# A change to a kernel

A Trainium2 kernel in raw Bass. Each change is traced through the code before it is run; then its result is given, and at the end why.

## The inputs

From the reference program:

~~~python
D_MODEL = 1024
BATCH = 1
SEQ = 512
DEPTH = 1
HEAD_DIM = 64
ATTN_SCALE = HEAD_DIM ** -0.5
QBLK = 128
A_HEADS = 8
A_LATENT = 128
IDX_HEADS = 8
IDX_DIM = 64
IDX_SCALE = (IDX_HEADS * IDX_DIM) ** -0.5
TOPK_MAX = 256
B_HEADS = 4
C_GROUPS = ((128, 1), (512, 4), (2048, 16))
C_HEADS_PER_GROUP = 4
C_HEADS = C_HEADS_PER_GROUP * len(C_GROUPS)
N_BUCKETS = 32
MAX_DISTANCE = 2048
N_BIAS_HEADS = A_HEADS + B_HEADS + C_HEADS
D_FF = -(-8 * D_MODEL // (3 * 256)) * 256
N_BRANCH = 3
IN_SPLITS = (A_HEADS * HEAD_DIM, A_LATENT, IDX_HEADS * IDX_DIM, IDX_DIM, IDX_HEADS,
             B_HEADS * 2 * HEAD_DIM, B_HEADS * 2 * HEAD_DIM, B_HEADS * 2 * HEAD_DIM,
             C_HEADS * HEAD_DIM, C_HEADS * HEAD_DIM, C_HEADS * HEAD_DIM,
             D_MODEL, D_MODEL, D_MODEL)
IN_WIDTH = sum(IN_SPLITS)
EPS = 1e-6
kernel_name = 'hybrid_dsa_diff_dilated_gated_block'
_drawn_inputs = setup_inputs
def setup_inputs(seed: int = 0) -> dict:
    key = jax.random.key(seed)
    ks = jax.random.split(key, 24)
    f32 = jnp.float32
    nrm = lambda k, shape, s: jax.random.normal(k, shape, f32) * s
    gain = lambda k, shape: 1.0 + 0.02 * jax.random.normal(k, shape, f32)
    L, D = DEPTH, D_MODEL
    return {
        'x': nrm(ks[0], (BATCH, SEQ, D), 1.0),
        'c': nrm(ks[1], (BATCH, D), 1.0),
        'w_ada': nrm(ks[2], (L, D, 6 * D), D ** -0.5),
        'b_ada': nrm(ks[3], (L, 6 * D), 0.02),
        'g_norm1': gain(ks[4], (L, D)),
        'w_in': nrm(ks[5], (L, D, IN_WIDTH), D ** -0.5),
        'w_uk': nrm(ks[6], (L, A_HEADS, HEAD_DIM, A_LATENT), HEAD_DIM ** -0.5),
        'w_uv': nrm(ks[7], (L, A_HEADS, A_LATENT, HEAD_DIM), A_LATENT ** -0.5),
        'g_kv': gain(ks[8], (L, A_LATENT)),
        'lam_q1': nrm(ks[9], (L, HEAD_DIM), 0.1),
        'lam_k1': nrm(ks[10], (L, HEAD_DIM), 0.1),
        'lam_q2': nrm(ks[11], (L, HEAD_DIM), 0.1),
        'lam_k2': nrm(ks[12], (L, HEAD_DIM), 0.1),
        'g_subln': gain(ks[13], (L, 2 * HEAD_DIM)),
        'w_branch_a': nrm(ks[14], (L, A_HEADS * HEAD_DIM, D), (A_HEADS * HEAD_DIM) ** -0.5),
        'w_branch_b': nrm(ks[15], (L, B_HEADS * 2 * HEAD_DIM, D), (B_HEADS * 2 * HEAD_DIM) ** -0.5),
        'w_branch_c': nrm(ks[16], (L, C_HEADS_PER_GROUP * HEAD_DIM, D), (C_HEADS_PER_GROUP * HEAD_DIM) ** -0.5),
        'w_out': nrm(ks[17], (L, D, D), D ** -0.5),
        'g_norm2': gain(ks[18], (L, D)),
        'w_gate_up': nrm(ks[19], (L, D, 2 * D_FF), D ** -0.5),
        'w_down': nrm(ks[20], (L, D_FF, D), D_FF ** -0.5),
        'rel_bias': nrm(ks[21], (N_BUCKETS, N_BIAS_HEADS), 0.5),
        'g_final': gain(ks[22], (D,)),
    }
def setup_inputs(seed=0):
    import zlib
    import numpy as np
    out = dict(_drawn_inputs(seed))
    spreads = {}
    factors = {'g_norm1': 4.097,
     'g_kv': 8.0,
     'lam_q1': 22.987,
     'lam_k1': 34.566,
     'lam_k2': 40.128,
     'g_subln': 28.778,
     'g_norm2': 4.641,
     'g_final': 8.138,
     'lam_q2': 8.0}
    for name, (base, spread) in spreads.items():
        noise = np.random.default_rng([zlib.crc32(name.encode()), seed]).standard_normal(out[name].shape)
        drawn = base * np.exp(spread * noise) if base else spread * noise
        out[name] = __import__('jax').numpy.asarray(drawn.astype(out[name].dtype))
    for name, factor in factors.items():
        out[name] = (out[name] * factor).astype(out[name].dtype)
    return out
~~~

## The kernel

This version passes the check below. Parts that the changes do not touch are left out, as marked.

~~~python
from contextlib import ExitStack
import concourse.bass as bass
from concourse import mybir
F32 = mybir.dt.float32
F32R = mybir.dt.float32r
ALU = mybir.AluOpType
ACT = mybir.ActivationFunctionType
P = 128
D = 1024
S = 512
KT = D // P
NBLK = S // P
DH = 64
A_H, B_H, C_H = 8, 4, 4
DFF = 2816
FT = DFF // P
CW = 256
TOPK = 128
EPS = 1e-6
ATTN_SCALE = DH ** -0.5
IDX_SCALE = (8 * 64) ** -0.5
LAM_INIT = 0.8 - 0.6
BIG = 1e30
UNSEEN = -3.0e38
TAKEN = -3.4e38
COL_AQ, COL_AKV, COL_IQ, COL_IKW = 0, 512, 640, 1152
COL_BQ, COL_BK, COL_BV = 1224, 1736, 2248
COL_CQ, COL_CK, COL_CV = 2760, 3528, 4296
COL_Z = 5064
W_AB, W_C0, W_C1 = 640, 384, 256
FL_AB = 0
FL_C0 = FL_AB + 12 * W_AB
FL_C1 = FL_C0 + 4 * W_C0
FL_C2 = FL_C1 + 4 * W_C1
FL_W = FL_C2 + 4 * W_C1
ROW_AB, ROW_C0, ROW_C1, ROW_C2, ROW_W = 0, 640, 1024, 1280, 1536
CH_A, CH_CQK, CH_CV, CH_BQK, CH_BV, CH_Z, CH_OUT, CH_GU, CH_DN, CH_END = 0, 6, 12, 14, 18, 20, 40, 43, 65, 77
TL_A, TL_CQK, TL_CV, TL_ATT = 0, 14, 26, 30
MIX_C1, MIX_A, MIX_B, N_MIX = 16, 32, 64, 80
N_STEP = 88
FIRST_KTS = (range(0, 5), range(5, 8))
# ... lines 42 to 48 stand in the diff
        return v - 2 if v % 2 else v - 3
    return min(v - 2, N_MIX - 1)
def multiplied_upto(v):
    if v < MIX_B:
        return v - 4 if v % 2 else v - 3
    return min(v - 3, N_MIX - 1)
def steps_begun_at(v):
    if v < MIX_B:
        return () if v % 2 else (v, v + 1)
    return (v,) if v < N_MIX else ()
def transposes_at(v):
    return range(max(transposed_upto(v - 1) + 1, 0), transposed_upto(v) + 1)
def products_at(v):
# ... lines 62 to 67 stand in the diff
    return v // 4 if v < MIX_A else v % 4
def width_of(v):
    if v < MIX_C1:
        return P if v < 4 else 2 * P
    if v < MIX_A:
        return 2 * P
    return P * (v % 4 + 1)
def index_steps(t):
    return range(4 * (t - 7), 4 * (t - 7) + 4) if t < 10 else range(12 + 3 * (t - 10), 15 + 3 * (t - 10))
def qlat_at(v):
    return {30: (0,), 34: (1,), 37: (2, 3), 45: (4, 5), 53: (6, 7)}.get(v, ())
def uv_after(p):
    return {37: 0, 41: 1, 45: 2, 50: 3, 54: 4, 58: 5, 62: 6, 64: 7}.get(p)
def ob_at(v):
    return (v - 73) // 4 if 73 <= v <= 85 and (v - 73) % 4 == 0 else None
def dense_at(v):
    if v < MIX_B + 2 and v % 2:
        return None
    if v < MIX_A:
        return ("bqk", v // 4), range(2 * (v % 4), 2 * (v % 4) + 4)
    n, part = divmod(v - MIX_A - 2, 4)
    if 0 <= n < 8:
        return ("bv", n), range(2 * part, 2 * part + 4)
    for n, v0 in enumerate(Z_STEPS):
        if v0 <= v < v0 + 3:
            return ("z", n), (range(0, 3), range(3, 6), range(6, 8))[v - v0]
    return None
def dense_ending_at(v):
    d = dense_at(v)
    return d[0] if d is not None and KT - 1 in d[1] else None
def chunk_starting_at(v):
# ... lines 99 to 105 stand in the diff
    for v in range(N_STEP):
        if len(qlat_at(v)) == 1:
            names.append(("qlat", qlat_at(v)[0]))
        if dense_at(v) is not None and 0 in dense_at(v)[1]:
            names.append(dense_at(v)[0])
        for p in products_at(v):
            if uv_after(p) is not None:
                names.append(("uv", uv_after(p)))
        if len(qlat_at(v)) == 2:
            names += [("qlat", h) for h in qlat_at(v)]
        if v in OC_STEPS:
            names.append(("oc", OC_STEPS.index(v)))
        if ob_at(v) is not None:
            names.append(("ob", ob_at(v)))
    return {n: TL_ATT + t for t, n in enumerate(names)}
ATT_TILE = attention_tiles()
TL_Z = TL_ATT + len(ATT_TILE)
TL_OUT = TL_Z + 42
def tile_z(g):
    return TL_Z + 6 + 12 * (g - 1) if g else TL_Z
def chunk_z(g):
    return CH_Z + 5 * g
TL_GU = TL_OUT
HW = D // 2
QW = HW // 2
DN_KTS = ((0, 4), (4, 8), (8, 12), (12, 16), (16, 20), (20, 22), (20, 22), (0, 4), (4, 8), (8, 12), (12, 16), (16, 20))
assert TL_Z % 2 == 0
def use(n, i=0, per=0):
    assert per % 2 == 0
    return n % 2, n // 2 + (per // 2) * i
def hybrid_block(nc, a, out):
    ctx = ExitStack()
    def place(name, at_kb, shape, dt=F32):
        return nc.alloc_sbuf_tensor_at(name, shape, dt, offset=16512 + int(at_kb * 1024))
    def sem(name):
        return ctx.enter_context(nc.semaphore(name))
    with ctx:
        h_hi = place("h_hi", 0, [P, KT, S], F32R)
        h_lo = place("h_lo", 16, [P, KT, S], F32R)
        w_raw = [place(f"w_raw{s}", 32 + 8 * s, [P, KT, CW]) for s in range(2)]
        w_hi = [place(f"w_hi{s}", 48 + 8 * s, [P, KT, CW], F32R) for s in range(2)]
        w_lo = [place(f"w_lo{s}", 64 + 8 * s, [P, KT, CW], F32R) for s in range(2)]
        ident = place("ident", 80, [P, P])
        ones = place("ones", 80.5, [P, P])
        gkv = place("gkv", 81, [P, P])
        cst = place("cst", 81.5, [P, 768])
        R = 84.5
        x_nat = place("x_nat", R + 33, [P, NBLK, D])
        junk = [place(f"junk{b}", R + 49 + 4 * b, [P, D]) for b in range(2)]
        prow = place("prow", R + 57, [P, P])
# ... lines 156 to 158 left out
        lamv = place("lamv", R + 71.5, [P, 4, DH])
        lamj = place("lamj", R + 73, [P, 2, DH])
# ... lines 161 to 178 left out
        bqk = place("bqk", R + 69, [P, 8, S])
# ... lines 180 to 200 left out
        w_uv = place("w_uv_sb", R + 121.25, [P, A_H, DH])
# ... lines 202 to 256 left out
        s_ps = [bank("s_ps0"), bank("s_ps1")]
# ... lines 258 to 260 left out
        query_ps = [tile_ps[0], tile_ps[1], s_ps[0], s_ps[1]]
# ... lines 262 to 264 left out
        first_ps = [t_ps[0], t_ps[1], s_ps[0], s_ps[1]]
# ... lines 266 to 339 left out
        tab_in = [sem("tab_in0"), sem("tab_in1")]
        scores_made = sem("scores_made")
# ... lines 342 to 397 left out
        def out_bank(b, half_):
            return [[s_ps[0], s_ps[1], o_ps[0], o_ps[1]], [t_ps[1], tile_ps[0], tile_ps[1], s_ps[0]]][half_][b]
        def xt_bank(kt):
            return [s_ps[0], s_ps[1], t_ps[0], t_ps[1]][kt % 4]
        def product_bank(t):
            n = t - TL_Z
            return {0: s_ps[0], 1: s_ps[1], 4: t_ps[0], 5: t_ps[1]}.get(n, tile_ps[t % 2])
# ... lines 405 to 407 left out
        def nl_of(k):
            if k < MIX_B:
                return nl[k % NL_RING], (k - NL_RING if k >= NL_RING else None)
            j = k - MIX_B
# ... lines 412 to 414 left out
            return b, (MIX_B - 7 + j if j < 7 else mix_of(k - NLB_RING))
        def table_of(v):
# ... lines 417 to 419 left out
            if v < MIX_A:
# ... lines 421 to 423 left out
        def cols(c0, n):
            return w_in[:, c0:c0 + n].rearrange("(k p) n -> p k n", p=P)
        @block.sync
        def _(sp):
            n_loaded = [0, 0]
            def load(n, parts):
# ... lines 430 to 432 left out
                for kt, c0, src in parts:
                    sp.dma_start(w_raw[s][:, 0:kt, c0:c0 + src.shape[2]], src).then_inc(w_loaded[s], 16)
# ... lines 435 to 454 left out
            with sp.Fori(0, 3) as i:
                for j, c0 in enumerate((COL_CQ, COL_CK)):
                    s, k = use(CH_CQK + j, i, 2)
                    sp.wait_ge(w_split[s], k)
                    sp.dma_start(w_raw[s][:], w_in[:, bass.ds(c0 + i * CW, CW)].rearrange("(k p) n -> p k n", p=P)) \
# ... lines 460 to 475 left out
            with sp.Fori(0, 2) as i:
                for j, c0 in enumerate((COL_BQ, COL_BK)):
                    s, k = use(CH_BQK + j, i, 2)
                    sp.wait_ge(w_split[s], k)
                    sp.dma_start(w_raw[s][:], w_in[:, bass.ds(c0 + i * CW, CW)].rearrange("(k p) n -> p k n", p=P)) \
# ... lines 481 to 484 left out
            for n in range(A_H + B_H):
                if n < 2:
                    sp.wait_ge(shifted, MIX_C1)
                elif n - 2 < A_H:
                    sp.wait_ge(shifted, MIX_A + 4 * (n - 1))
                else:
                    sp.wait_ge(shifted, MIX_B + 8 * (n - 1 - A_H))
# ... lines 492 to 572 left out
        def _(pool):
# ... lines 574 to 599 left out
            for j, n in enumerate(("lam_q1", "lam_k1", "lam_q2", "lam_k2")):
                pool.dma_start(lamv[:, j, :], a[n].to_broadcast([P, DH])).then_inc(small_in, 16)
            pool.dma_start(gkv[:], a["g_kv"].to_broadcast([P, P])).then_inc(small_in, 16)
            pool.wait_ge(brow_out, 3)
            for r0, n, c0, w, f0 in ((0, 12, ROW_AB, W_AB, FL_AB), (12, 4, ROW_C0, W_C0, FL_C0),
                                     (16, 4, ROW_C1, W_C1, FL_C1), (20, 4, ROW_C2, W_C1, FL_C2)):
                pool.dma_start(row_dram[0, f0:f0 + n * w].rearrange("(n w) -> n w", w=w), brow[r0:r0 + n, c0:c0 + w]) \
# ... lines 607 to 613 left out
            def mask_table(v):
                h, i = divmod(v - MIX_A, 4)
# ... lines 616 to 621 left out
                pool.wait_ge(shifted, max(v - 1, MIX_A))
                pool.tensor_tensor(tm[v % 2][:, 0:w], table_of(v), score[:, off:off + w], ALU.add) \
                    .then_inc(masked, 1)
            for v in range(MIX_A - 1, MIX_B + 16 + 1):
                if MIX_A <= v + 1 < MIX_B:
                    mask_table(v + 1)
                if MIX_A <= v - 1 < MIX_B:
                    pool.wait_ge(recip_made, v - MIX_A)
                    b = nl_of(v - 1)[0][:, 0:width_of(v - 1)]
                    pool.tensor_scalar(b, b, recip[:, v - 1:v], 1.0, ALU.mult, ALU.mult).then_inc(normed, 1)
                if MIX_B <= v - 1 < N_MIX:
                    k = subs_of(v - 1)[1]
                    pool.wait_ge(recip_made, v - MIX_A)
# ... lines 635 to 671 left out
        def _(pe):
# ... lines 673 to 676 left out
            def tile_start(t, i=0, per=0):
# ... lines 678 to 680 left out
                elif t >= 2:
# ... lines 682 to 713 left out
            pe.transpose(s_ps[0][:, 0:81], prow[0:81, :], ident[0:81, 0:81]).then_inc(pe0, 1)
            pe.wait_ge(oh_in, 32)
            for j in range(3):
                pe.matmul([t_ps[0], t_ps[1], s_ps[1]][j][0:24, :], relb[:, :], onehot[:, j * S:(j + 1) * S],
# ... lines 718 to 818 left out
            def index_scores(n):
# ... lines 820 to 822 left out
                ps = [s_ps[0], s_ps[1], t_ps[0], t_ps[1]][n % 4]
                pe.matmul(ps[:, 0:P * (i + 1)], iq_split[:, h, i * P:(i + 1) * P],
                          ik_hi[:, 0:P * (i + 1)], start=True, stop=False)
                pe.matmul(ps[:, 0:P * (i + 1)], iq_split[:, h, i * P:(i + 1) * P],
# ... lines 827 to 830 left out
            for r in range(NBLK):
                mm = pe.transpose(o_ps[0][:, 8 * r:8 * r + 8], iw_T[64:72, r * P:(r + 1) * P], ident[64:72, 64:72])
            mm.then_inc(akv_t, 1)
            wait_tile_out(pe, 4)
            for r in range(NBLK):
                mm = pe.transpose(o_ps[1][:, r * P:(r + 1) * P], akv_T[:, r * P:(r + 1) * P], ident[:])
            mm.then_inc(akv_t, 1)
            for t in (7, 8, 9):
                if t == 8:
                    s = chunk_ready(4)
                for q, n in enumerate(index_steps(t)):
                    project(s, t, h_hi, h_lo, straight[2 * q:2 * q + 2], t % 2 * P, first=q == 0, last=q == 3)
                    index_scores(n)
            s = chunk_ready(5)
            for r in range(NBLK):
                b = tile_start(10 + r)
                for q, n in enumerate(index_steps(10 + r)):
                    for kt in (range(0, 3), range(3, 6), range(6, 8))[q]:
                        hh, hl = h_hi[:, kt, r * P:(r + 1) * P], h_lo[:, kt, r * P:(r + 1) * P]
                        pe.matmul(tile_ps[b][:, 0:CW], hh, w_hi[s][:, kt, :], start=kt == 0, stop=False)
                        pe.matmul(tile_ps[b][:, 0:CW], hh, w_lo[s][:, kt, :], start=False, stop=False)
                        mm = pe.matmul(tile_ps[b][:, 0:CW], hl, w_hi[s][:, kt, :], start=False, stop=kt == KT - 1)
                    if q == 2:
                        mm.then_inc(tile_made[b], 1)
                    index_scores(n)
            pe.wait_ge(kv_norm, 1)
            for r in range(NBLK):
                mm = pe.transpose(o_ps[1][:, r * P:(r + 1) * P], kv_nat[:, r, :], ident[:])
            mm.then_inc(kvt_made, 1)
            with pe.Fori(0, 3) as i:
                for j in range(2):
                    project_two(CH_CQK + j, TL_CQK + 2 * j, i, 2, 4)
            def turn_values(m):
                wait_tile_out(pe, TL_CV + m)
                if m >= 2:
                    pe.wait_ge(cv_copied, m - 1)
                for r in range(NBLK):
                    mm = pe.transpose(t_ps[m % 2][:, r * P:(r + 1) * P], pt[m % 2][:, r * P:(r + 1) * P], ident[:])
                mm.then_inc(cv_turned, 1)
            s = chunk_ready(12)
            for m in range(2):
                project(s, TL_CV + m, h_hi, h_lo, straight, m * P)
            s = chunk_ready(13)
            project(s, TL_CV + 2, h_hi, h_lo, straight, 0)
            turn_values(0)
            turn_values(1)
            project(s, TL_CV + 3, h_hi, h_lo, straight, P)
            turn_values(2)
            def near(t, h):
                return cqk[DH * (h % 2):DH * (h % 2) + DH, t + h // 2, :]
# ... lines 881 to 887 stand in the diff
                    h = v % 4
                    mm = pe.matmul(ps[:, 0:w], near(0, h)[:, i * P:(i + 1) * P],
                                   near(6, h)[:, (i + 1) * P - w:(i + 1) * P], start=True, stop=True)
                elif v < MIX_A:
                    h, r = v % 4, (v - MIX_C1) // 4
                    for g in range(2):
                        mm = pe.matmul(ps[:, g * P:(g + 1) * P], near(2 + 2 * g, h)[:, r * P:(r + 1) * P],
                                       near(8 + 2 * g, h)[:, r * P:(r + 1) * P], start=True, stop=True)
                elif v < MIX_B:
                    h = (v - MIX_A) // 4
                    if i == 0:
                        wait_tile_out(pe, ATT_TILE["qlat", h])
# ... lines 900 to 906 stand in the diff
                if v < MIX_A:
                    pe.wait_ge(exped, v + 1)
                elif v < MIX_B:
                    pe.wait_ge(normed, v - MIX_A + 1)
                else:
                    pe.wait_ge(mixed, v - MIX_B + 1)
                if v >= 2:
                    pe.wait_ge(pt_ready, v - 1)
                src = nl_of(subs_of(v)[0])[0]
                for j in range(width_of(v) // P):
                    mm = pe.transpose(t_ps[v % 2][:, j * P:(j + 1) * P], src[:, j * P:(j + 1) * P], ident[:])
                mm.then_inc(transposed, 1)
            def times_values(v):
                if v == MIX_B:
                    wait_tile_out(pe, ATT_TILE["bv", 6])
                    wait_tile_out(pe, ATT_TILE["bv", 7])
                pe.wait_ge(pt_ready, v + 1)
                g = v // 4
                if v % 4 == 0 and g >= 2:
                    if v < MIX_A + 8:
                        pe.wait_ge(o_read[g % 2], g // 2)
                    elif v < MIX_B + 8:
                        pe.wait_ge(olat_in, g - 2 - MIX_A // 4 + 1)
                    else:
                        pe.wait_ge(ob_scaled, g - 2 - MIX_B // 4 + 1)
                o, p_t, nj = o_ps[g % 2], pt[v % 2], width_of(v) // P
                for j in range(nj):
                    p_j, flags = p_t[:, j * P:(j + 1) * P], dict(start=j == 0, stop=j == nj - 1)
                    if v < MIX_C1:
                        h, i = v % 4, v // 4
                        mm = pe.matmul(o[:, h * DH:(h + 1) * DH], p_j, cv[:, i + 1 - nj + j, h * DH:(h + 1) * DH],
                                       **flags)
                    elif v < MIX_A:
                        h, r = v % 4, (v - MIX_C1) // 4
                        c0 = CW * (1 + j) + h * DH
                        mm = pe.matmul(o[:, h * DH:(h + 1) * DH], p_j, cv[:, r, c0:c0 + DH], **flags)
                    elif v < MIX_B:
                        i = v % 4
                        mm = pe.matmul(o[:, i * P:(i + 1) * P], kv_nat[:, j, :], p_j, **flags)
                    else:
                        h, i = (v - MIX_B) // 4, v % 4
                        mm = pe.matmul(o[:, i * P:(i + 1) * P], p_j, bv[:, j, h * P:(h + 1) * P], **flags)
                if v % 4 == 3:
                    mm.then_inc(o_made[g % 2], 1)
                else:
                    mm.then_inc(pt_used, 1)
            def latent_queries(h):
                b = tile_start(ATT_TILE["qlat", h])
                if h == 0:
                    pe.wait_ge(wu_in, 32)
                d0 = DH * (h % 2)
                pe.matmul(tile_ps[b][:], w_uk[d0:d0 + DH, h // 2, :], aq_T[d0:d0 + DH, h // 2, :],
                          start=True, stop=True).then_inc(tile_made[b], 1)
            def up_values(h):
                b = tile_start(ATT_TILE["uv", h])
                pe.wait_ge(olat_in, h + 1)
                pe.matmul(tile_ps[b][0:DH, :], w_uv[:, h, :], olat[:], start=True, stop=True) \
                    .then_inc(tile_made[b], 1)
            def transpose_c(t):
                b = tile_start(ATT_TILE["oc", t])
                pe.wait_ge(oc_mixed, NBLK)
                for r in range(NBLK):
                    mm = pe.transpose(tile_ps[b][:, r * P:(r + 1) * P], o_near[:, r, t * P:(t + 1) * P], ident[:])
                mm.then_inc(tile_made[b], 1)
            def transpose_b(h):
                b = tile_start(ATT_TILE["ob", h])
                pe.wait_ge(ob_scaled, h + 1)
                for r in range(NBLK):
                    mm = pe.transpose(tile_ps[b][:, r * P:(r + 1) * P], olat[:, r * P:(r + 1) * P], ident[:])
                mm.then_inc(tile_made[b], 1)
            def project_z(v):
                if chunk_starting_at(v) is not None:
                    chunk_ready(chunk_starting_at(v))
                (_, n), kts = dense_at(v)
                project((CH_Z + n // 2) % 2, ATT_TILE["z", n], h_hi, h_lo, [(k, k) for k in kts], n % 2 * P,
                        first=0 in kts, last=KT - 1 in kts)
            def project_b(v):
                if chunk_starting_at(v) is not None:
                    chunk_ready(chunk_starting_at(v))
                (kind, n), kts = dense_at(v)
                t = ATT_TILE[kind, n]
                if kind == "bqk":
                    project((CH_BQK + n // 2) % 2, t, h_hi, h_lo, [(k, k) for k in kts], n % 2 * P,
                            first=0 in kts, last=KT - 1 in kts)
                    return
                s, r = (CH_BV + n // 4) % 2, n % 4
                b = tile_start(t) if 0 in kts else t % 2
                for kt in kts:
                    hh, hl = h_hi[:, kt, r * P:(r + 1) * P], h_lo[:, kt, r * P:(r + 1) * P]
                    pe.matmul(tile_ps[b][:, 0:CW], hh, w_hi[s][:, kt, :], start=kt == 0, stop=False)
                    pe.matmul(tile_ps[b][:, 0:CW], hh, w_lo[s][:, kt, :], start=False, stop=False)
                    mm = pe.matmul(tile_ps[b][:, 0:CW], hl, w_hi[s][:, kt, :], start=False, stop=kt == KT - 1)
                if KT - 1 in kts:
                    mm.then_inc(tile_made[b], 1)
            pe.wait_ge(idx_relu, 24)
            pe.wait_ge(kv_ready, 1)
            for v in range(N_STEP):
                if len(qlat_at(v)) == 1:
                    latent_queries(qlat_at(v)[0])
# ... lines 1006 to 1014 stand in the diff
                    else:
                        project_b(v)
                if v == 0:
                    turn_values(3)
                for p in products_at(v):
                    if uv_after(p) is not None:
                        up_values(uv_after(p))
                for t in transposes_at(v):
                    if t < 2:
                        pe.wait_ge(cv_copied, 3 + t)
                    transpose_probs(t)
                for p in products_at(v):
                    times_values(p)
                if len(qlat_at(v)) == 2:
                    for h in qlat_at(v):
                        latent_queries(h)
                if v in OC_STEPS:
                    transpose_c(OC_STEPS.index(v))
                if ob_at(v) is not None:
                    transpose_b(ob_at(v))
            four, of_c = straight[0:4], [(4, 0), (5, 1)]
            s = chunk_ready(chunk_z(0) + 3)
            for m in (1, 0):
                project(s, TL_Z + m, oa_hi, oa_lo, four, m * P, bank=product_bank(TL_Z + m))
            wait_tile_out(pe, ATT_TILE["ob", 2])
            wait_tile_out(pe, ATT_TILE["ob", 3])
            s = chunk_ready(chunk_z(0) + 4)
            for m in (1, 0):
                project(s, TL_Z + 2 + m, ob_hi, ob_lo, four, m * P)
            for m in (1, 0):
                project(s, TL_Z + 4 + m, oc_hi, oc_lo, of_c, m * P, bank=product_bank(TL_Z + 4 + m))
            for g in range(1, 4):
                ch, tl = chunk_z(g), tile_z(g)
                project_two(ch + 0, tl + 0)
                project_two(ch + 1, tl + 2, x=(oa_hi, oa_lo), kts=four)
                project_two(ch + 2, tl + 4)
                project_two(ch + 3, tl + 6)
                project_two(ch + 4, tl + 8, x=(ob_hi, ob_lo), kts=four)
                pe.wait_ge(ada2_added, 8 * g)
                if g == 1:
                    gate_row(ada2_sum, s_ps)
                else:
                    mod_columns(ada2_sum, 8, 8 + 8 * g)
                project_two(ch + 4, tl + 10, x=(oc_hi, oc_lo), kts=of_c)
            def turned(kt, c0, n):
                return first_ps[kt // 2][:, kt % 2 * 2 * P + c0:kt % 2 * 2 * P + c0 + n]
            def turn_normed(b):
                if b == 0:
                    pe.wait_ge(out_read, NBLK)
                if b == 2:
# ... lines 1065 to 1175 left out
        def _(act):
            def make_hi(n, t_before, i=0, per=0, tper=0, used=None, kt=KT, wide=0, part=False, n_cols=CW):
# ... lines 1178 to 1181 left out
                elif t_before is not None:
# ... lines 1183 to 1189 left out
            def evacuate(t, dst, scale=1.0, i=0, per=0, width=S, parts=P):
                wait_tile_made(act, t, i, per)
                b = t % 2
                nc.scalar.activation(dst, tile_ps[b][0:parts, 0:width], ACT.Copy, scale=scale) \
                    .then_inc(tile_out[b], 1)
            act.wait_ge(cols_ready, 1)
            act.activation(c_exp, c_col, ACT.Exp, scale=-1.0).then_inc(c_exp_made, 1)
            for b in range(NBLK):
# ... lines 1198 to 1200 left out
                act.activation(junk[b % 2][:], x_nat[:, b, :], ACT.Square, scale=D ** -0.5,
                               accum_out=ms_x[:, b:b + 1]).then_inc(x_sq, 1)
            for j, ps in enumerate((t_ps[0], t_ps[1], s_ps[1])):
                act.wait_ge(pe0, j + 2)
                act.activation(brow[:, j * S:(j + 1) * S], ps[0:24, :], ACT.Copy).then_inc(brow_out, 1)
            act.wait_ge(pow_out, 1)
            for b in range(2):
                act.activation(x_nat[:, b, :], x_nat[:, b, :], ACT.Copy, scale=rs_x[:, b:b + 1]).then_inc(x_scaled, 1)
# ... lines 1209 to 1211 left out
            def hidden_hi(kt):
                act.activation(h_hi[:, kt, :], x_T[:, kt, :], ACT.Identity, bias=shift1[:, kt:kt + 1],
                               scale=amp1[:, kt:kt + 1]).then_inc(h_hi_made, 1)
# ... lines 1215 to 1233 left out
            def query_hi(t):
                wait_tile_made(act, t)
                act.activation(iq_split[0:DH, 2 * t, :], query_ps[t][0:DH, :], ACT.Copy)
                act.activation(iq_split[DH:P, 2 * t + 1, :], query_ps[t][DH:P, :], ACT.Copy).then_inc(iq_hi_made, 1)
# ... lines 1238 to 1244 left out
            act.activation(ik_hi[0:DH, :], key_ps[1][0:DH, :], ACT.Copy)
            act.activation(ik_hi[DH:P, :], key_ps[1][0:DH, :], ACT.Copy)
            act.activation(iw_T[64:72, :], key_ps[1][64:72, :], ACT.Copy, scale=IDX_SCALE).then_inc(ik_hi_made, 1)
            make_hi(4, 5)
            def index_relu(n):
# ... lines 1250 to 1253 left out
                act.activation(relu_t[n % 4][:, 0:w], [s_ps[0], s_ps[1], t_ps[0], t_ps[1]][n % 4][:, 0:w], ACT.Relu) \
# ... lines 1255 to 1264 left out
            for b in range(NBLK):
                blk = slice(b * P, (b + 1) * P)
                act.activation(junk[0][:, blk], o_ps[1][:, blk], ACT.Square, scale=P ** -0.5,
# ... lines 1268 to 1275 left out
            def evacuate_residues(t, dst, scale=1.0):
                wait_tile_made(act, t)
                nc.scalar.activation(dst.rearrange("p (r t) -> p r t", r=4),
                                     tile_ps[t % 2][:].rearrange("p (t r) -> p r t", r=4), ACT.Copy, scale=scale) \
                    .then_inc(tile_out[t % 2], 1)
            for i in range(3):
                for j, scale in enumerate((-ATTN_SCALE, 1.0)):
                    make_hi(CH_CQK + 2 * i + j + 1, TL_CQK + 4 * i + 2 * j - 1)
                    for m in range(2):
                        t, dst = TL_CQK + 4 * i + 2 * j + m, cqk[:, 2 * i + 6 * j + m, :]
                        if i == 0:
                            evacuate(t, dst, scale)
                        else:
                            evacuate_residues(t, dst, scale)
# ... lines 1290 to 1304 left out
            def exponentials(k):
                act.wait_ge(shifted, k + 1)
                b = nl_of(k)[0][:, 0:width_of(mix_of(k))]
                act.activation(b, b, ACT.Exp, bias=negmax[:, k:k + 1], scale=-1.0,
# ... lines 1309 to 1319 left out
            def split_hi(name, dst, parts=P, scale=1.0):
                t = ATT_TILE[name]
                wait_tile_made(act, t)
                act.activation(dst, tile_ps[t % 2][0:parts, :], ACT.Copy, scale=scale).then_inc(att_hi, 1)
            for v in range(N_STEP):
                if v and dense_ending_at(v - 1) is not None:
                    kind, n = dense_ending_at(v - 1)
                    if kind == "bqk":
                        evacuate(ATT_TILE["bqk", n], bqk[:, n // 2 // 2 * 2 + n // 2 % 2 * 4 + n % 2, :],
                                 1.0 if n // 2 % 2 else -ATTN_SCALE)
                    elif kind == "bv":
                        evacuate(ATT_TILE["bv", n], bv[:, n % 4, n // 4 * CW:(n // 4 + 1) * CW], width=CW)
                for u in steps_begun_at(v):
                    for k in subs_of(u):
# ... lines 1334 to 1336 left out
                if v and chunk_starting_at(v - 1) is not None:
                    n = chunk_starting_at(v - 1)
                    before = {14: TL_CV + 3, 18: ATT_TILE["bqk", 7], 19: ATT_TILE["bv", 3], 20: ATT_TILE["bv", 7],
# ... lines 1340 to 1353 left out
                for p in products_at(v):
                    if uv_after(p) is not None:
                        h = uv_after(p)
                        d0 = DH * (h % 2)
                        split_hi(("uv", h), oa_hi[d0:d0 + DH, h // 2, :], DH)
                if chunk_starting_at(v) in (18, 19):
                    n = chunk_starting_at(v) + 1
                    make_hi(n, ATT_TILE["bqk", 7] if n == 19 else ATT_TILE["bv", 3], kt=4, part=True)
# ... lines 1362 to 1365 left out
                for p in products_at(v):
                    if MIX_A <= p < MIX_B and p % 4 == 3:
                        g = p // 4
                        act.wait_ge(o_made[g % 2], g // 2 + 1)
                        if p > MIX_A + 3:
                            wait_tile_made(act, ATT_TILE["uv", (p - MIX_A) // 4 - 1])
                        act.activation(olat[:], o_ps[g % 2][:], ACT.Copy).then_inc(olat_in, 1)
                    if MIX_B <= p and p % 4 == 3:
                        g, h = p // 4, (p - MIX_B) // 4
# ... lines 1375 to 1377 left out
                        for i in range(NBLK):
                            act.activation(junk_b[:, i * P:(i + 1) * P], o_ps[g % 2][:, i * P:(i + 1) * P], ACT.Square,
                                           scale=P ** -0.5, accum_out=ms_b[:, 4 * h + i:4 * h + i + 1]) \
# ... lines 1381 to 1387 left out
                if ob_at(v) is not None:
                    split_hi(("ob", ob_at(v)), ob_hi[:, ob_at(v), :], scale=g_sub_s)
# ... lines 1390 to 1419 left out
            def square_half(b, h, made, first, done, junk_of):
# ... lines 1421 to 1423 left out
                elif h:
                    act.wait_ge(first, b + 3)
                act.activation(junk_of[b % 2][:], x1[:, b, h * HW:(h + 1) * HW], ACT.Square, scale=D ** -0.5,
# ... lines 1427 to 1435 left out
            def scale_first(b):
# ... lines 1437 to 1439 left out
                act.activation(xn[b % 2][:, 0:HW], x1[:, b, 0:HW], ACT.Copy, scale=rs_n[:, b:b + 1])                     .then_inc(xn_made[0], 1)
            def normed_hi(p, kts):
                act.wait_ge(xn_turned, 2 * p + 2)
                for kt in kts:
                    act.activation(h_hi[:, kt, 2 * P * p:2 * P * (p + 1)],
                                   first_ps[kt // 2][:, kt % 2 * 2 * P:(kt % 2 + 1) * 2 * P], ACT.Identity,
                                   bias=shift2[:, kt:kt + 1], scale=amp2[:, kt:kt + 1]).then_inc(h2_hi_made, 1)
# ... lines 1447 to 1481 left out
            for c in range(1, 12):
                if c == 1:
                    used = None
                elif c == 7:
# ... lines 1486 to 1492 left out
            for b in range(NBLK):
                if b < NBLK - 1:
                    square_half(b, 1, x2_made, half2_sq, x2_sq, sq2_junk)
                else:
                    for q in range(2):
                        act.wait_ge(x2_made, NBLK + q)
                        act.wait_ge(x2_sq, NBLK - 2 + q)
                        act.activation(sq2_junk[1 - q][:, 0:QW], x1[:, b, HW + q * QW:HW + (q + 1) * QW], ACT.Square,
                                       scale=D ** -0.5, accum_out=ms_q if q else ms_n[:, b:b + 1]).then_inc(x2_sq, 1)
                act.wait_ge(rstd2, b + 1)
                act.wait_ge(x2_scaled, b + 1)
                act.activation(o_nat[:, b, 0:HW], x1[:, b, 0:HW], ACT.Copy, scale=rs_n[:, b:b + 1]) \
# ... lines 1505 to 1508 left out
        def _(dve):
# ... lines 1510 to 1526 left out
            dve.tensor_copy(pcol, s_ps[0][:, 0:81]).then_inc(cols_ready, 1)
# ... lines 1528 to 1550 left out
            def amplitude(q):
                dve.wait_ge(mod1_made, q + 1)
                k0, n = FIRST_KTS[q][0], len(FIRST_KTS[q])
                for g in range(2):
                    c0 = 8 * g + k0
                    ins = dve.tensor_tensor(mod[:, c0:c0 + n], [sum_ps, last_ps][q][g][:, 0:n, 0], b_ada[:, c0:c0 + n], ALU.add)
# ... lines 1557 to 1591 left out
            for j in range(2):
                ins = dve.tensor_tensor_reduce(out=lamj[:, j, :], in0=lamv[:, 2 * j, :], in1=lamv[:, 2 * j + 1, :],
                                               scale=1.0, scalar=0.0, op0=ALU.mult, op1=ALU.add,
# ... lines 1595 to 1600 left out
            def query_lo(t):
                dve.wait_ge(iq_hi_made, t + 1)
                for h, (d0, d1) in ((2 * t, (0, DH)), (2 * t + 1, (DH, 0))):
                    ins = dve.tensor_tensor(iq_split[d1:d1 + DH, h, :], query_ps[t][d0:d0 + DH, :],
                                            iq_split[d0:d0 + DH, h, :].bitcast(F32), ALU.subtract)
# ... lines 1606 to 1611 left out
            for d1 in (0, DH):
                ins = dve.tensor_tensor(ik_lo[d1:d1 + DH, :], key_ps[1][0:DH, :], ik_hi[0:DH, :].bitcast(F32),
# ... lines 1614 to 1620 left out
            def index_add(n):
                h, i = n // 3, n % 3 + 1
                c0, w = blocks[i]
                acc = score[:, c0:c0 + w]
# ... lines 1625 to 1634 left out
                if n == 12:
                    dve.wait_ge(kv_sq, NBLK)
                    dve.tensor_scalar(ms_kv, ms_kv, EPS, None, ALU.add).then_inc(pow_in, 1)
                if n == 13:
                    make_lo(6)
                if n == 17:
                    dve.wait_ge(pow_out, 2)
                    for b in range(NBLK):
                        ins = dve.scalar_tensor_tensor(out=kv_nat[:, b, :], in0=o_ps[1][:, b * P:(b + 1) * P],
                                                       scalar=rs_kv[:, b:b + 1], in1=gkv[:], op0=ALU.mult,
                                                       op1=ALU.mult)
                    ins.then_inc(kv_norm, 1)
            dve.wait_ge(idx_added, 24)
            def select_keys(group, done, n_ops, i=0, per=0):
                n = done
                before = {}
                for _ in range(4):
                    for blk in group:
                        c0, w = blocks[blk]
                        if blk in before:
                            dve.wait_ge(topk_seq, before[blk] + per * i)
                            if per:
                                dve.sem_inc(topk_step, 1)
                        dve.max(top8[:, 8 * blk - 8:8 * blk], score[:, c0:c0 + w]).then_inc(topk_seq, 1)
                        n += 1
                        before[blk] = n
                    for blk in group:
                        c0, w = blocks[blk]
                        dve.wait_ge(topk_seq, before[blk] + per * i)
                        if per:
                            dve.sem_inc(topk_step, 1)
                        dve.match_replace(out=score[:, c0:c0 + w], in_to_replace=top8[:, 8 * blk - 8:8 * blk],
                                          in_values=score[:, c0:c0 + w], imm_value=TAKEN).then_inc(topk_seq, 1)
                        n += 1
                        before[blk] = n
                assert n == done + n_ops
                dve.wait_ge(topk_seq, n + per * i)
            dve.wait_ge(kvt_made, 1)
            dve.tensor_copy(kv_T[:], o_ps[1][:]).then_inc(kv_ready, 1)
            assert TOPK == 8 * 4 * (3 + 1)
            with dve.Fori(0, 3) as i:
                make_lo(CH_CQK + 1, i, 2)
                select_keys((1, 2), 0, 16, i, 24)
                make_lo(CH_CQK + 2, i, 2)
                select_keys((3,), 16, 8, i, 24)
            make_lo(13)
            select_keys((1, 2), 72, 16)
            make_lo(14)
            select_keys((3,), 88, 8)
            dve.tensor_scalar(score[:], score[:], (TAKEN + UNSEEN) / 2, BIG, ALU.is_gt, ALU.mult) \
                .then_inc(mask_ready, 1)
# ... lines 1686 to 1692 stand in the diff
                    dve.wait_ge(tab_far_in, 32)
                table = table_of(v)
                if MIX_A <= v < MIX_B:
                    h, i = divmod(v - MIX_A, 4)
                    if i:
                        dve.wait_ge(masked, 3 * h + i)
                        table = tm[v % 2][:, 0:w]
                    else:
                        dve.wait_ge(tab_in[h % 2], 16 * (h // 2 + 1))
                elif v >= MIX_B and v % 4 == 0:
                    h = (v - MIX_B) // 4 + A_H
                    dve.wait_ge(tab_in[h % 2], 16 * (h // 2 + 1))
# ... lines 1705 to 1711 stand in the diff
                t = ATT_TILE[name]
                dve.wait_ge(att_hi, n + 1)
                src = tile_ps[t % 2][0:parts, :]
                if scale is None:
                    dve.tensor_tensor(dst, src, hi.bitcast(F32), ALU.subtract).then_inc(tile_out[t % 2], 1)
                else:
                    dve.scalar_tensor_tensor(out=dst, in0=src, scalar=scale, in1=hi.bitcast(F32), op0=ALU.mult,
                                             op1=ALU.subtract).then_inc(tile_out[t % 2], 1)
            def reciprocal(u):
                if MIX_A <= u < MIX_B:
                    dve.wait_ge(exped, u + 1)
                    dve.reciprocal(recip[:, u:u + 1], expsum[:, u:u + 1]).then_inc(recip_made, 1)
            n_split = 0
            for v in range(N_STEP):
                for u in steps_begun_at(v):
                    shift(subs_of(u)[0])
                if v % 2:
                    for u in (v - 1, v):
                        reciprocal(u)
                if v < MIX_B and lo_at(v) is not None:
                    make_lo(lo_at(v))
                if MIX_B <= v - 1 < N_MIX:
                    k0, k1 = subs_of(v - 1)
                    dve.wait_ge(exped, k1 + 1)
                    dve.reciprocal(recip[:, k0:k1 + 1], expsum[:, k0:k1 + 1]).then_inc(recip_made, 1)
                if MIX_B <= v < N_MIX:
                    shift(subs_of(v)[1])
                if MIX_B <= v - 1 < N_MIX:
                    k0, k1 = subs_of(v - 1)
                    w = width_of(v - 1)
                    dve.wait_ge(normed, v - MIX_A)
                    b0, b1 = nl_of(k0)[0][:, 0:w], nl_of(k1)[0][:, 0:w]
                    dve.scalar_tensor_tensor(out=b0, in0=b0, scalar=recip[:, k0:k0 + 1], in1=b1, op0=ALU.mult,
                                             op1=ALU.add).then_inc(mixed, 1)
                if v >= MIX_B and lo_at(v) is not None:
                    make_lo(lo_at(v), kt=4 if lo_at(v) == chunk_z(0) + 3 else KT)
                for p in products_at(v):
                    if uv_after(p) is not None:
                        h = uv_after(p)
                        d0 = DH * (h % 2)
                        split_lo(n_split, ("uv", h), oa_lo[d0:d0 + DH, h // 2, :], oa_hi[d0:d0 + DH, h // 2, :], DH)
                        n_split += 1
                for p in products_at(v):
                    if p < MIX_A and p % 4 == 3:
                        g = p // 4
                        dve.wait_ge(o_made[g % 2], g // 2 + 1)
                        dst = o_near[:, g, :] if g < 4 else o_far[:, g - 4, 0:CW]
                        dve.tensor_copy(dst, o_ps[g % 2][:, 0:CW]).then_inc(o_read[g % 2], 1)
                        if g == 7:
                            dve.wait_ge(exped, MIX_A)
# ... lines 1762 to 1786 left out
                if 45 <= v < 45 + NBLK:
                    b = v - 45
                    for g, o in enumerate((o_near[:, b, :], o_far[:, b, 0:CW])):
                        o_h = o.rearrange("p (h e) -> p h e", e=DH)
                        w_h = c_wgt[:, 16 * g + 4 * b:16 * g + 4 * b + 4].unsqueeze(2).to_broadcast([P, 4, DH])
# ... lines 1792 to 1801 left out
                if v >= 72 and (v - 72) % 4 == 0 and h < B_H:
                    g = MIX_B // 4 + h
# ... lines 1804 to 1816 left out
                if ob_at(v) is not None:
                    h = ob_at(v)
                    split_lo(n_split, ("ob", h), ob_lo[:, h, :], ob_hi[:, h, :], scale=g_sub_s)
# ... lines 1820 to 1866 left out
            for g in range(1, 4):
                ch, tl = chunk_z(g), tile_z(g)
                make_lo(ch + 1, kt=4)
                if g == 2:
                    dve.wait_ge(gate1_in, 16)
                    dve.wait_ge(mod_made, 1)
                    for j in range(2):
                        ins = dve.tensor_tensor(gate1_row[:, j * HW:(j + 1) * HW], s_ps[j][:],
# ... lines 1875 to 2009 left out
def bias_onehot():
# ... lines 2011 to 2018 left out
    def fill(c0, dist, seen, step=1):
        for j, (d, ok) in enumerate(zip(dist, seen)):
            hot[bucket(d * step) if ok else 32, c0 + j] = -1.0 if ok else BIG
# ... lines 2022 to 2044 left out
~~~

## The check

Each version is built for the chip and then run in the instruction-level simulator with its race detector on. The run must end, and the outputs must be finite and agree with the reference within bounds. A version can fail by a data race, a semaphore race, a deadlock, NaN or inf, wrong values, a read of memory that it has not written, or a refusal by the build. The simulator fills memory that was never written with NaN and refuses most reads of bytes that still belong to an earlier tile.

## Change 1, to the kernel above

~~~diff
--- before.py
+++ after.py
@@ -42,7 +42,7 @@
 SUM_W = 100
 N_DIRECT = (2, 1)
 OC_STEPS = (51, 57)
-Z_STEPS = (66, 69, 72, 76, 80, 84)
+Z_STEPS = (66, 70, 74, 78, 81, 84)
 NL_RING, NLB_RING = 4, 7
 def transposed_upto(v):
     if v < MIX_B:
@@ -62,6 +62,15 @@
     return range(max(multiplied_upto(v - 1) + 1, 0), multiplied_upto(v) + 1)
 def subs_of(v):
     return [v] if v < MIX_B else [MIX_B + 2 * (v - MIX_B), MIX_B + 2 * (v - MIX_B) + 1]
+def shares_bank(v):
+    return v >= MIX_B and v % 4 == 1
+def paired_subs(v):
+    return [k for m in range(2) for k in (subs_of(v)[m], subs_of(v + 1)[m])]
+def scores_in_bank(k):
+    v = mix_of(k)
+    if v < MIX_B or v % 4 > 1:
+        return k + 1
+    return subs_of(v // 4 * 4)[0] + 2 * (k % 2) + 2
 def mix_of(k):
     return k if k < MIX_B else MIX_B + (k - MIX_B) // 2
 def blk_of(v):
@@ -99,7 +108,7 @@
     return {0: 14, 8: 15, 16: 16, 24: 17, MIX_A + 2: 18, MIX_A + 18: 19, Z_STEPS[0]: 20, Z_STEPS[2]: 21,
             Z_STEPS[4]: 22}.get(v)
 def lo_at(v):
-    return {2: 15, 10: 16, 18: 17, 26: 18, MIX_A + 5: 19, MIX_A + 21: 20, Z_STEPS[0] + 2: 21, Z_STEPS[2] + 4: 22,
+    return {2: 15, 10: 16, 18: 17, 26: 18, MIX_A + 5: 19, MIX_A + 21: 20, Z_STEPS[0] + 2: 21, Z_STEPS[2] + 2: 22,
             Z_STEPS[4] + 2: 23}.get(v)
 def attention_tiles():
     names = []
@@ -881,7 +890,7 @@
             def scores(k):
                 v = mix_of(k)
                 w, i = width_of(v), blk_of(v)
-                if k >= 2:
+                if k >= 2 and not shares_bank(v):
                     pe.wait_ge(shifted, k - 1)
                 ps = s_ps[k % 2]
                 if v < MIX_C1:
@@ -900,7 +909,8 @@
                     mm = pe.matmul(ps[:, 0:w], qlat[h % 3][:, i * P:(i + 1) * P], kv_T[:, 0:w], start=True, stop=True)
                 else:
                     h, m = (v - MIX_B) // 4, k % 2
-                    mm = pe.matmul(ps[:, 0:w], bqk[DH * m:DH * m + DH, h, i * P:(i + 1) * P],
+                    c0 = P if shares_bank(v) else 0
+                    mm = pe.matmul(ps[:, c0:c0 + w], bqk[DH * m:DH * m + DH, h, i * P:(i + 1) * P],
                                    bqk[DH * m:DH * m + DH, 4 + h, 0:w], start=True, stop=True)
                 mm.then_inc(scores_made, 1)
             def transpose_probs(v):
@@ -1006,9 +1016,13 @@
                 if v == MIX_B:
                     wait_tile_out(pe, ATT_TILE["bqk", 6])
                     wait_tile_out(pe, ATT_TILE["bqk", 7])
-                for u in steps_begun_at(v):
-                    for k in subs_of(u):
+                if v >= MIX_B and v % 4 == 0 and v < N_MIX:
+                    for k in paired_subs(v):
                         scores(k)
+                elif v < MIX_B or v % 4 > 1:
+                    for u in steps_begun_at(v):
+                        for k in subs_of(u):
+                            scores(k)
                 if dense_at(v) is not None:
                     if dense_at(v)[0][0] == "z":
                         project_z(v)
@@ -1686,7 +1700,7 @@
             def shift(k):
                 v = mix_of(k)
                 w = width_of(v)
-                dve.wait_ge(scores_made, k + 1)
+                dve.wait_ge(scores_made, scores_in_bank(k))
                 if k == 0:
                     dve.wait_ge(tab_near_in, 16)
                 if k == MIX_C1:
@@ -1705,7 +1719,8 @@
                 b, before = nl_of(k)
                 if before is not None:
                     dve.wait_ge(transposed, before + 1)
-                dve.tensor_tensor_reduce(out=b[:, 0:w], in0=s_ps[k % 2][:, 0:w], in1=table, scale=1.0, scalar=3e38,
+                c0 = P if shares_bank(v) else 0
+                dve.tensor_tensor_reduce(out=b[:, 0:w], in0=s_ps[k % 2][:, c0:c0 + w], in1=table, scale=1.0, scalar=3e38,
                                          op0=ALU.add, op1=ALU.min, accum_out=negmax[:, k:k + 1]) \
                     .then_inc(shifted, 1)
             def split_lo(n, name, dst, hi, parts=P, scale=None):
~~~

### Trace

1. The hunks in order.
   - `Z_STEPS` moves from (66,69,72,76,80,84) to (66,70,74,78,81,84). This touches `dense_at`, `chunk_starting_at`, `lo_at`, the `ATT_TILE` numbers and `tile_ps`.
   - New helpers are `shares_bank`, `paired_subs` and `scores_in_bank`.
   - `lo_at` places chunk 22 at `Z_STEPS[2] + 2`.
   - `scores` drops its `shifted` wait when `shares_bank(v)` and writes `s_ps[k % 2]` from column 128.
   - The PE step loop issues four scores at v%4==0 and none at v%4==1 (B part).
   - `shift` waits on `scores_made` at `scores_in_bank(k)` and reads from column `c0`.

2. PE order. At v=64, `subs_of(64)`=[64,65] and `subs_of(65)`=[66,67], so `paired_subs` gives 64, 66, 65, 67. At v=65 neither branch runs. At v=66 and 67 the second branch issues 68, 69 and 70, 71. At v=76 the list is 88, 90, 89, 91. At v=80 the `v < N_MIX` test fails, and 80%4 is not above 1. At v=82 `steps_begun_at` is empty. Every k in 64..95 is issued once, before any use.

3. Are the `scores_made` counts right for the permuted order? 64 increments precede v=64. After 64 and 66 the count is 66; after 65 and 67 it is 68. `scores_in_bank` gives k=64: 64+0+2=66; k=65: 68; k=66: 66; k=67: 68. For v=76 (k=88..91) the values are 90, 92, 90, 92, with 88 increments earlier. For k=68 it is k+1=69, and all of 64..67 come first. The Trainium skill states that MATMULs start and complete in program order, so each count names definite matmuls.

4. Can PE write a bank that DVE is reading? `shift(64)` waits for 66, so both bank-0 matmuls have finished before its first read; `shift(65)` waits for 68 likewise. `shift(66)` follows on DVE with nothing written to bank 0 in between, provided the next writer holds back. That writer is k=68, waiting `shifted` >= 67: DVE shifts run 64, 65, 66 in order, so 67 includes the read of 66. k=69 waits for 68, which includes 67. k=72 waits for 71, which includes `shift(70)`.

5. Is the dropped wait for k=66 needed against earlier readers? Bank 0 was last read by `shift(62)`. k=64 waits `shifted` >= 63 directly ahead on PE, and 66 follows it. For k=67, k=65 waits for 64, which includes `shift(63)`. At v=68, k=74 follows k=72, whose wait of 71 includes `shift(70)`. The removed waits are covered by queue neighbours.

6. Bank contents. k=64 writes columns 0:128. k=66 has width 256 and writes 128:384, within 512 fp32. Its `start=True` clears written-bits of the whole bank but no data, as the Trainium skill's PSUM page states. k=64 was one complete start/stop matmul, so nothing later accumulates there. DVE reads 128:384 for k=66, with output still 0:256 and a table of the same width, so the shapes agree. Both matmuls in a bank use the same `DH * m` rows (m=0 for 64 and 66, m=1 for 65 and 67), so two row tiles never share a bank.

7. Deadlock in the score chain. `shift(64)` needs PE 64 and 66, held only by `shifted` >= 63. `shift(65)` needs 65 and 67, held by `shifted` >= 64, which comes from `shift(63)` at DVE v=62. None needs a shift of its own group. PE's v=66 scores need `shift(66)` and `shift(67)` at DVE v=65; the latter needs `transposed` >= 61, met at PE v=63, and lies ahead of DVE's `normed` wait. No cycle appears. Operands: `wait_tile_out` on bqk 6 and 7 stands above all four scores, and h is the same for v and v+1.

8. z tiles. Spans are now 66-68, 70-72, 74-76, 78-80, 81-83, 84-86, with no overlap and full kt ranges. With z0 as tile e, the list is z0 e, uv7 e+1 (v=67), z1 e+2, ob0 e+3 (73), z2 e+4, ob1 e+5 (77), z3 e+6, z4 e+7, ob2 e+8 (81, after the dense part), z5 e+9, ob3 e+10. The number of tiles is unchanged, so `TL_Z` and its parity hold. No two open tiles share a bank: z4 and ob2 differ in parity, as do z5 and ob3, z0 and uv7.

9. Bank reuse. z2 needs z1 out, ended at 72. z3 needs z2 out, ended at 76. z4 needs ob1 out, whose `split_lo` is at DVE v=77. ob0 needs uv7 out, and ob1 needs ob0 out. A tight one is ob2 at PE v=81, which needs z3 out, ended at PE v=80. Would the reader of z3 come after `split_hi(("ob", 2))` on its own queue at v=81, closing a cycle? The z evacuation lines are left out. The printed ACT loop places `split_hi` for ob near its end, and bqk/bv evacuations for a tile ending at v-1 at the top. An evacuation before line 1388 at v=81 depends only on PE v=80, leaving no cycle. No printed line puts it later.

10. Chunks. `chunk_starting_at` gives 66: 20, 74: 21, 81: 22. z0 and z1 use chunk 20, z2 and z3 chunk 21, z4 and z5 chunk 22 by `CH_Z + n // 2`. `lo_at` gives 68: 21, 76: 22, 83: 23, each two steps after a chunk start, while ACT's matching block runs at v-1's start plus one (67, 75, 82). Chunk 22 refills chunk 20's slot after z1 ended at 72; chunk 23 refills chunk 21's slot after z3 ended at 80. PE needs 21 at 74, 22 at 81, and 23 only after the loop. The names in `before` for 21 and 22 are left out, but tile numbers are looked up by name where printed.

11. Split order. `n_split` and `att_hi` count uv7, ob0, ob1, ob2, ob3 in step order on both engines, unchanged. The closing `wait_tile_out` on ob 2 and ob 3 falls on e+8 and e+10, the same numbers as before.

12. Forecast. The riskiest new access is k=66 writing bank 0 without a wait beside k=64's unread columns; `dve.wait_ge(scores_made, scores_in_bank(k))` with value 66, and k=68's wait on `shifted` 67, close it. The remaining doubt is the unseen place of z3's evacuation against ob2. The printed lines show no fault, so the version should pass.

Verdict before the run: it passes the check (chance of passing: 81 in 100).

### Result

The version passed the check. It also gave the right result on a Trainium2 chip.

## Why change 1 passed

A near version failed with a data race:

~~~text
PsumBankConflict: PSUM bank conflict (core 0): DVE READ(s_ps0) and the earlier PE WRITE(s_ps0) both use PSUM bank 2, partitions 0-31, and nothing orders them: the earlier instruction is PE instruction #1623 and engine DVE is only synchronized with PE instructions through #1621.
Prior Instruction I-2696 :  PE Matmult out=[dt.float32@s_ps0_set+128:[[512, 128], [1, 256]]] in=[dt.float32@bqk_109_set+2048:[[4096, 64], [1, 256]], dt.float32@bqk_109_set+128:[[4096, 64], [1, 128]]] start_tensor_calc=True stop_tensor_calc=True tile_size=(64, 128) tile_position=(0, 0)  update:S[scores_made]++1
[cut]
~~~

From that version to this one:

~~~diff
--- before.py
+++ after.py
@@ -65,4 +65,11 @@
 def shares_bank(v):
     return v >= MIX_B and v % 4 == 1
+def paired_subs(v):
+    return [k for m in range(2) for k in (subs_of(v)[m], subs_of(v + 1)[m])]
+def scores_in_bank(k):
+    v = mix_of(k)
+    if v < MIX_B or v % 4 > 1:
+        return k + 1
+    return subs_of(v // 4 * 4)[0] + 2 * (k % 2) + 2
 def mix_of(k):
     return k if k < MIX_B else MIX_B + (k - MIX_B) // 2
@@ -1011,5 +1018,5 @@
                     wait_tile_out(pe, ATT_TILE["bqk", 7])
                 if v >= MIX_B and v % 4 == 0 and v < N_MIX:
-                    for k in (*subs_of(v), *subs_of(v + 1)):
+                    for k in paired_subs(v):
                         scores(k)
                 elif v < MIX_B or v % 4 > 1:
@@ -1694,5 +1701,5 @@
                 v = mix_of(k)
                 w = width_of(v)
-                dve.wait_ge(scores_made, k + 1)
+                dve.wait_ge(scores_made, scores_in_bank(k))
                 if k == 0:
                     dve.wait_ge(tab_near_in, 16)
~~~

The easiest place to break is bank `s_ps0` at step 64. PE writes k=64 to columns 0:128 and then, with no `shifted` wait of its own, k=66 to columns 128:384 of the same bank. DVE must not read k=64 until both writes are done. `dve.wait_ge(scores_made, scores_in_bank(k))` asks for 66 when k is 64. `paired_subs` issues 64, 66, 65, 67, so a count of 66, two above the 64 increments made before step 64, means that both `s_ps0` matmuls have completed. For `s_ps1` the value is 68. The next writers, k=68 and k=69, wait for `shifted` 67 and 68, so DVE has read both halves.

The near version issued 64, 65, 66, 67 and waited for `k + 1`, which is 65 for k=64. Its message names a PE write of 256 columns at `s_ps0_set+128`, with `bqk` offsets 2048 and 128: h=0, block 1, hence k=66. DVE was synchronized through #1621, and the write is #1623. That fits 64, 65, 66 issued in a row; the read is likely `shift(64)`.

The deciding rule is on the Trainium skill's PSUM page and in the message: ordering goes by bank and quadrant, so disjoint columns do not help.

The trace in hindsight. The forecast was right. Steps 3 and 4 decided it: `scores_in_bank` recounts to 66, 68, 66, 68 for k=64 to 67 and to 90, 92, 90, 92 for k=88 to 91, and k=68 waits for `shifted` 67. Step 12 named the very access on which the near version failed. Step 7 worked the score chain for the first group only. Step 9 rested on left-out lines for z3's evacuation before ob2, and step 10 on the left-out part of `before`; the pass settles both doubts for this version. Step 7's `transposed` value of 61 comes from the printed return of `nl_of`, with lines above it left out.

To carry over. When two matmul results are packed into one PSUM bank and quadrant, and the second write has no wait of its own for the reader of the first, check that this reader waits for the last of these writes, and recount that wait against the order in which the writes are issued; disjoint columns do not separate the accesses.
